# A change to a kernel

A Trainium2 kernel in Tile for eight cores. Each change is traced through the code before it is run; then its result is given, and at the end why.

## The inputs

From the reference program:

~~~python
D_MODEL = 1024
BATCH = 1
SEQ = 512
DEPTH = 1
HEAD_DIM = 64
RWKV_HEADS = 12
RWKV_WIDTH = RWKV_HEADS * HEAD_DIM
DECAY_LORA = 64
ICLR_LORA = 64
GATE_LORA = 128
ATTN_GROUPS = ((128, 1), (512, 4), (2048, 16))
HEADS_PER_GROUP = 4
ATTN_HEADS = HEADS_PER_GROUP * len(ATTN_GROUPS)
ATTN_WIDTH = ATTN_HEADS * HEAD_DIM
ATTN_OUT_WIDTH = HEADS_PER_GROUP * HEAD_DIM
ATTN_BLOCK = 128
ROPE_THETA = 10000.0
D_FF = -(-8 * D_MODEL // (3 * 256)) * 256
SHIFT_WIDTH = 3 * RWKV_WIDTH + DECAY_LORA + ICLR_LORA + GATE_LORA
IN_WIDTH = SHIFT_WIDTH + 3 * ATTN_WIDTH + 2 * D_MODEL
NORM_EPS = 1e-6
GN_EPS = 64e-5
kernel_name = "hybrid_rwkv7_dilated_attn_gated_block"
_drawn_inputs = setup_float32
def setup_float32(seed: int = 0) -> dict:
    key = jax.random.key(0)
    ks = iter(jax.random.split(key, 32))
    f32 = jnp.float32
    nrm = lambda shape, sc: jax.random.normal(next(ks), shape, f32) * sc
    L, D, RW = DEPTH, D_MODEL, RWKV_WIDTH
    return {
        "x": nrm((BATCH, SEQ, D), 1.0),
        "c": nrm((BATCH, D), 1.0),
        "w_ada": nrm((L, D, 6 * D), 0.5 * D ** -0.5),
        "b_ada": nrm((L, 6 * D), 0.02),
        "g_pre_mix": 1.0 + nrm((L, D), 0.05),
        "g_post_mix": 1.0 + nrm((L, D), 0.05),
        "w_in": nrm((L, D, IN_WIDTH), D ** -0.5),
        "mu_shift": jax.random.uniform(next(ks), (L, SHIFT_WIDTH), f32, 0.0, 1.0),
        "w0": jax.random.uniform(next(ks), (L, RW), f32, -5.0, -0.5),
        "w2": nrm((L, DECAY_LORA, RW), 0.1 * DECAY_LORA ** -0.5),
        "a0": nrm((L, RW), 0.5),
        "a2": nrm((L, ICLR_LORA, RW), 0.5 * ICLR_LORA ** -0.5),
        "g2": nrm((L, GATE_LORA, RW), GATE_LORA ** -0.5),
        "k_k": 0.85 + nrm((L, RW), 0.05),
        "k_a": 1.0 + nrm((L, RW), 0.05),
        "r_k": nrm((L, RWKV_HEADS, HEAD_DIM), 0.1),
        "lnx_w": 1.0 + nrm((L, RW), 0.05),
        "lnx_b": nrm((L, RW), 0.02),
        "w_a": nrm((L, RW, D), RW ** -0.5),
        "w_b": nrm((L, ATTN_OUT_WIDTH, D), ATTN_OUT_WIDTH ** -0.5),
        "w_out": nrm((L, D, D), D ** -0.5),
        "g_pre_ffn": 1.0 + nrm((L, D), 0.05),
        "g_post_ffn": 1.0 + nrm((L, D), 0.05),
        "w_ffn_in": nrm((L, D, 2 * D_FF), D ** -0.5),
        "w_ffn_out": nrm((L, D_FF, D), D_FF ** -0.5),
    }
def setup_float32(seed=0):
    import zlib
    import numpy as np
    out = dict(_drawn_inputs(seed))
    spreads = {}
    factors = {'g_post_mix': 3.384,
     'w2': 8.0,
     'k_k': 3.272,
     'k_a': 2.807,
     'lnx_w': 4.983,
     'lnx_b': 8.0,
     'g_pre_ffn': 2.806,
     'g_post_ffn': 4.11}
    for name, (base, spread) in spreads.items():
        noise = np.random.default_rng([zlib.crc32(name.encode()), seed]).standard_normal(out[name].shape)
        drawn = base * np.exp(spread * noise) if base else spread * noise
        out[name] = __import__('jax').numpy.asarray(drawn.astype(out[name].dtype))
    for name, factor in factors.items():
        out[name] = (out[name] * factor).astype(out[name].dtype)
    return out
def setup_inputs():
    return {k: jnp.asarray(v).astype(jnp.bfloat16) for k, v in setup_float32(0).items()}
~~~

## The kernel

This version passes the check below. Parts that the changes do not touch are left out, as marked.

~~~python
import numpy as np
import ml_dtypes
from concourse import mybir
import concourse.bass as bass
import concourse.tile as tile
AF = mybir.ActivationFunctionType
OP = mybir.AluOpType
BF = mybir.dt.bfloat16
F32 = mybir.dt.float32
U16 = mybir.dt.uint16
GROUPS = [list(range(8))]
LN2 = 0.6931471805599453
def input_shard_spec():
    return {}
def _consts():
    p = np.arange(128)[:, None]
    q = np.arange(128)[None, :]
    ident = (p == q).astype(np.float32)
    ones2 = (p // 64 == q // 64).astype(np.float32)
    pair = (p % 64 == q % 64).astype(np.float32)
    i2 = (p % 64 == np.arange(64)[None, :]).astype(np.float32)
    c64 = np.arange(64)[None, :]
# ... lines 23 to 25 left out
    cent = ident - ones2 / 64.0
    ca = np.concatenate([ident, ones2, ones2 / 64.0, pair / 1024.0, i2, up_s, lo_s, ones, cent], 1)
    inv = 10000.0 ** (-np.arange(32, dtype=np.float64) / 32)
    def rope(t):
        ang = t[..., None] * inv
        c, s = np.cos(ang), np.sin(ang)
        return np.concatenate([c, c], -1), np.concatenate([-s, s], -1)
    sa = np.arange(128)
    tk = 4 * sa[:, None] + np.arange(4)[None, :]
    cck, ssk = rope(tk.astype(np.float64))
    m = np.arange(128)
    NEG = -1e30
    m1 = np.where(m[None, :] <= m[:, None], 0.0, NEG)
    m2 = np.where((m[None, :] <= m[:, None]) & ((m[:, None] - m[None, :]) % 4 == 0), 0.0, NEG)
    cb = np.concatenate([cck.reshape(128, 256), ssk.reshape(128, 256), m1, m2], 1)
    co = []
    for par in range(2):
        to = 4 * m[:, None] + 2 * np.arange(2)[None, :] + par
        cco, sso = rope(to.astype(np.float64))
        keys = tk.T.reshape(-1)
        d = to[:, :, None] - keys[None, None, :]
        m0 = np.where((d >= 0) & (d <= 128), 0.0, NEG)
        co.append(np.concatenate([cco.reshape(128, 128), sso.reshape(128, 128), m0.reshape(128, 1024)], 1))
    b = lambda a: np.ascontiguousarray(a).astype(ml_dtypes.bfloat16)
    return b(ca), b(cb), b(np.stack(co))
def kernel(tc, ins, outs, dbg=None):
    nc = tc.nc
# ... lines 53 to 56 left out
    x = ins["x"][0]
    w_in = ins["w_in"][0].rearrange("(k p) n -> p k n", p=128)
    w_ada = ins["w_ada"][0].rearrange("(p k) n -> p k n", p=128)
    pid = nc.sync.partition_id()
    off = (pid // 2) * 192 + (pid % 2) * 64
    par = pid % 2
    jh = (pid // 2) * 64
    parp = nc.gpsimd.partition_id() % 2
    pidt = nc.tensor.partition_id()
    from contextlib import ExitStack
    with ExitStack() as es:
        sb = es.enter_context(tc.sbuf_pool(name="sb", bufs=1))
        ps = es.enter_context(tc.psum_pool(name="ps", bufs=4))
        pa = es.enter_context(tc.psum_pool(name="pa", bufs=4))
        TAGS = dict(h2a0="hTo", fa0="xn", rcv0="xt", rcv1="wao", fa1="wae", h2a1="xn", zg="lnn", part="hT", wf="wr", x1="P", prod="tw",
                    wo0="xt", wo1="xn", w2f="ada2", wb="ada1", h2n="sq", h2T="rn", mT="na", YTr="fk", yl0="yl0", su0="enP", su1="ta", su2="tg",
                    fo="kkn", jkz="jk", jkx="jk", jkf="jk", junk2="junk")
        def T(shape, dt, name, bufs=1):
            tag = TAGS.get(name, name)
            if name[:2] in ("Qn", "Sn"):
                tag, bufs = name[:3], 2
            if name[:3] == "tmp":
                tag, bufs = "tmp", 2
            if tag in ("junk", "jk"):
                bufs = 2
            return sb.tile(shape, dt, name=name, tag=tag, bufs=bufs)
        def PS(name):
            return ps.tile([128, 512], F32, name=name, tag="bank")
        def PA(name):
            return pa.tile([128, 512], F32, name=name, tag="abank")
        act = nc.scalar.activation
        pre0 = nc.scalar.preload_act_table_set("exp_and_others")
        crow = T([128, 8], BF, "crow")
        nc.sync.dma_start(crow[:], ins["c"][0].rearrange("(p k) -> p k", p=128))
        xt = T([128, 4, 1024], BF, "xt")
        xv = x.rearrange("(i p) d -> p i d", p=128)
        ada1 = T([128, 8, 256], BF, "ada1")
        rows = lambda n: ins[n][0].rearrange("(k p) -> k p", p=128)
        ca = T([128, 960], BF, "ca")
        prA = T([56, 128], BF, "prA")
# ... lines 97 to 108 left out
        def loads2():
# ... lines 110 to 113 left out
            nc.sync.dma_start(prB[3:5, :], mus[2304:2560].rearrange("(k p) -> k p", p=128))
            sl = lambda n: ins[n][0][bass.ds(off, 128)].unsqueeze(0)
            nc.sync.dma_start(prB[5:6, :], sl("w0"))
            nc.sync.dma_start(prB[6:7, :], sl("a0"))
# ... lines 118 to 126 left out
        ones2 = ca[:, 128:256]
# ... lines 128 to 134 left out
        b4 = lambda a: a.unsqueeze(1).broadcast_to([128, 4, 64])
        def ag(o, i, rep=None, rear=None):
            with tc.collective(replica_groups=GROUPS, shared_outs=[o], sems=1) as cc:
                (r,) = cc.sems
                inc = cc.remote_dma_broadcast_einops(o, i, remote_sem=r, repeat=rep, rearrange=rear)
                cc.wait_inc(r, inc, acquire=[o])
# ... lines 141 to 165 left out
        g2 = T([128, 128], BF, "g2")
# ... lines 167 to 202 left out
        WO = []
        def loads3():
            for n in range(2):
                w_ = T([128, 4, 1024], BF, "wo%d" % n)
                WO.append(w_)
                for q in range(2):
                    nc.sync.dma_start(w_[:, 2 * q:2 * q + 2, :], wov[n][:, 2 * q:2 * q + 2, :])
        def loads4():
            w2f = T([128, 3, 1024], BF, "w2f")
            nc.gpsimd.tensor_copy(w2f[:, 0:3, 0:1], YT[:, 0:3].unsqueeze(2))
            nc.sync.dma_start(w2f[:, 0, :], wfo[bass.ds(pid * 352, 128), :])
            nc.sync.dma_start(w2f[:, 1, :], wfo[bass.ds(pid * 352 + 128, 128), :])
            nc.sync.dma_start(w2f[0:96, 2, :], wfo[bass.ds(pid * 352 + 256, 96), :])
            return w2f
# ... lines 217 to 268 left out
        C = lambda r: prU[:, r:r + 1]
# ... lines 270 to 276 left out
        ET = mybir.EngineType
        mid = ExitStack()
        mid.enter_context(tc.manual_schedule(engines={ET.PE, ET.DVE, ET.Activation}))
        ck = lambda i: slice(128 * i, 128 * i + 128)
        HS = [slice(0, 64), slice(64, 128)]
        lo_, hi_ = HS
        c4 = lambda a: a.rearrange("p (c t) -> p c t", t=128)
        c6 = lambda a: a.rearrange("p (c t) -> p c t", t=64)
        mm = nc.tensor.matmul
        ve = nc.vector
        def proj_mm(s, pj=None, ks=range(8)):
            pj = pj or PS("pj")
            for k in ks:
                mm(pj[:], wr[:, k, 128 * s:128 * s + 128], hT[:, k, :], start=k == 0, stop=k == 7)
            return pj
        def proj_ev(s, pj):
            tmp = T([128, 514], BF, "tmp%d" % s)
            nc.gpsimd.memset(tmp[:, 0:1], 0.0)
            act(tmp[:, 1:513], pj[:], AF.Copy, scale=C(s))
            o = T([128, 512], BF, "shf%d" % s)
            ve.scalar_tensor_tensor(o[:], pj[:], omm[:, s:s + 1], tmp[:, 0:512], OP.mult, OP.add)
            return o
# ... lines 299 to 317 left out
        P = T([128, 512], F32, "P")
# ... lines 319 to 339 left out
        WC = T([128, 4], F32, "WC")
# ... lines 341 to 346 left out
        k2 = T([128, 512], BF, "k2")
# ... lines 348 to 352 left out
        AR = T([128, 4, 2, 128], BF, "AR")
        u1 = T([128, 512], BF, "u1")
        ve.tensor_mul(c4(u1[:]), c4(kk0[:]), exP[:, :, 0:128])
        bn = T([128, 512], BF, "bn")
        ve.tensor_mul(bn[:], na[:], rn[:])
        ve.tensor_mul(AR[:, :, 0, :], c4(u1[:]), c4(rn[:]))
        rT = proj_ev(0, pj0)
# ... lines 360 to 368 left out
        S0, N1, OFF = [], [], []
# ... lines 370 to 378 left out
        for jr in range(2):
            nc.gpsimd.tensor_copy(hTo[:, :, jr, :], hv[:, :, jr, :, bass.ds(parp, 1)].rearrange("p k m o -> p k (m o)"))
        QK = [T([128, 448], BF, "qk%d" % jr) for jr in range(2)]
        kv0 = T([128, 4, 128], BF, "kv0")
        gsend = T([128, 4, 256], BF, "gsend")
        POS, PST = {}, {}
        hr = lambda k, i: hT[:, k, :].rearrange("p (m i) -> p i m", i=4)[:, i]
        def own(jr, ks):
            if jr not in POS:
                POS[jr] = PA("po")
            for k in ks:
                mm(POS[jr][:, 0:448], hTo[:, k, jr, :], won[:, k, :], start=k == 0, stop=k == 7)
        def own_ev(jr):
            act(QK[jr][:], POS[jr][:, 0:448], AF.Copy)
            rope_q(jr)
        def kv(i):
            if "kv" not in PST:
                PST["kv"] = PA("pkv")
            for k in range(8):
                mm(PST["kv"][:, ck(i)], hr(k, i), wst[:, k, 0:128], start=k == 0, stop=k == 7)
        def kv_ev():
            act(kv0[:], c4(PST["kv"][:]), AF.Copy)
            rope_k()
        def gate(i, ks=range(8)):
            g_ = i // 2
            if g_ not in PST:
                PST[g_] = PA("pst")
            for k in ks:
                mm(PST[g_][:, 256 * (i % 2):256 * (i % 2) + 256], hr(k, i), wst[:, k, 128:384], start=k == 0, stop=k == 7)
        def gate_ev(g_):
            sl_ = slice(2 * g_, 2 * g_ + 2)
            act(gsend[:, sl_, :], PST[g_][:].rearrange("p (i f) -> p i f", f=256), AF.Tanh, scale=0.5)
            nc.gpsimd.tensor_scalar(gsend[:, sl_, :], gsend[:, sl_, :], 0.5, 0.5, OP.mult, OP.add)
        TOK, PTK = {}, {}
        def tok(n):
            src, rhs = {"Vtk": (lambda i: vT[:, ck(i)], cent), "Atk": (lambda i: AR[:, i, 0, :], ident),
                        "Ktk": (lambda i: ka[:, ck(i)], ident), "Btk": (lambda i: bn[:, ck(i)], ident)}[n]
            pt = PTK[n] = PA("ptk")
            for i in range(4):
                if n == "Vtk":
                    mm(pt[:, ck(i)], src(i), rhs, start=True, stop=True)
                else:
                    nc.tensor.transpose(pt[:].bitcast(BF)[:, ck(i)], src(i), rhs)
        def tok_ev(n):
            o = TOK[n] = T([128, 4, 128], BF, n)
            if n == "Vtk":
                act(o[:], c4(PTK[n][:]), AF.Copy)
            else:
                ve.tensor_copy(o[:], c4(PTK[n][:].bitcast(BF)[:, 0:512]))
        SC, PSC = {}, {}
        def scores(nme):
            lt, a = {"B0": (ka, 0), "B1": (ka, 1), "A1": (bn, 1)}[nme]
            pb_ = PSC[nme] = [PA("psc") for h in range(2)]
            for i in range(4):
                for h in range(2):
                    mm(pb_[h][:, ck(i)], lt[HS[h], ck(i)], AR[HS[h], i, a, :], start=True, stop=True)
        def scores_ev(nme):
            for h in range(2):
                m = T([128, 4, 128], BF, "%s%d" % (nme, h))
                act(m[:], c4(PSC[nme][h][:]), AF.Copy)
                nc.gpsimd.affine_select(m[:], m[:], pattern=[[0, 4], [1, 128]], compare_op=OP.is_gt if nme == "B0" else OP.is_ge, fill=0.0, base=0, channel_multiplier=-1)
                SC[nme, h] = m
        RH = [T([128, 4, 128], BF, "rh%d" % h) for h in range(2)]
        PL = []
        def rhs_(h):
            pl = PA("pl")
            PL.append(pl)
            for i in range(4):
                mm(pl[:, 64 * i:64 * i + 64], SC["B0", h][:, i, :], TOK["Vtk"][:, i, 64 * h:64 * h + 64], start=True, stop=True)
        def rhs_ev():
            for h in range(2):
                act(RH[h][:, :, 0:64], c6(PL[h][:, 0:256]), AF.Copy)
        def rhs_cp():
            for h in range(2):
                nc.gpsimd.tensor_copy(RH[h][:, :, 64:128], TOK["Atk"][:, :, 64 * h:64 * h + 64])
        gt = T([128, 512], BF, "gt")
        bv = T([128, 512], BF, "bv")
        sg = T([128, 512], BF, "sg")
        rkk = T([128, 512], BF, "rkk")
        PB = {}
        def bonus():
            pgr = pg8[:].rearrange("p r t -> p (r t)")
            tmp = T([128, 514], BF, "tmp4")
            nc.gpsimd.memset(tmp[:, 0:1], 0.0)
            ve.tensor_scalar_mul(tmp[:, 1:513], pgr, C(4))
            pg = T([128, 512], BF, "shf4")
            ve.scalar_tensor_tensor(pg[:], pgr, omm[:, 4:5], tmp[:, 0:512], OP.mult, OP.add)
            def nxt():
                tg = T([128, 512], BF, "tg")
                actA(tg[:], pg[:], AF.Tanh, scale=0.5)
                nc.gpsimd.tensor_scalar(sg[:], tg[:], 0.5, 0.5, OP.mult, OP.add)
            return nxt
        def bonus_rkk():
            ve.scalar_tensor_tensor(rkk[:], rT[:], C(9), k2[:], OP.mult, OP.mult)
        def bonus_mm(n):
            PB[n] = PA("pb")
            mm(PB[n][:], ones2 if n == "b" else g2[:], (rkk if n == "b" else sg)[:], start=True, stop=True)
        def bonus_ev():
            ve.tensor_tensor(bv[:], PB["b"][:], vT[:], OP.mult)
            act(gt[:], PB["g"][:], AF.Copy)
            def nxt():
                ve.scalar_tensor_tensor(bv[:], bv[:], C(11), gt[:], OP.add, OP.mult)
            return nxt
        sm2 = T([128, 4], F32, "sm2")
        smb = T([128, 8, 4], F32, "smb")
        PM2 = []
        def mod2(i):
            if i == 0:
                PM2.append(PA("pm2"))
                nc.tensor.transpose(PM2[0][:].bitcast(BF)[:, 128:152], prC[:], ident[0:24, 0:24])
            for k in range(8):
                mm(PM2[0][:, i:i + 1], ada2[:, k, 128 * i:128 * i + 128], cT[:, k:k + 1], start=k == 0, stop=k == 7)
        def mod2_ev():
            ve.tensor_copy(prV[:], PM2[0][:].bitcast(BF)[:, 128:152])
            ve.tensor_copy(sm2[:], PM2[0][:, 0:4])
            ag(smb[:], sm2[:], rep="R p f -> S p R f")
        rowb = []
        vec = T([128, 4, 8], BF, "vec")
        PRW = []
        def rows_v():
            md = T([128, 32], F32, "md")
            ve.tensor_add(md[:], smb[:].rearrange("p r f -> p (r f)"), prT[:, 16:48])
            ve.tensor_mul(vec[:, 0, :], md[:, 0:8], prV[:, 0:8])
            ve.scalar_tensor_tensor(vec[:, 1, :], md[:, 16:24], 1.0, prV[:, 8:16], OP.add, OP.mult)
            ve.tensor_copy(vec[:, 2, :], md[:, 8:16])
            ve.tensor_mul(vec[:, 3, :], md[:, 24:32], prV[:, 16:24])
        def rows_mm(v):
            pr2 = PA("prow")
            PRW.append(pr2)
            for j in range(4):
                for h in range(2):
                    mm(pr2[64 * h:64 * h + 64, ck(j)], vec[:, v, 4 * h + j:4 * h + j + 1].broadcast_to([128, 64]), ident, start=True, stop=True)
        def rows_ev(v):
            rb = T([128, 512], BF, "row%d" % v)
            act(rb[:], PRW[v][:], AF.Copy)
            rowb.append(rb)
        cck = c6(cb[:, 0:256])
        ssk = c6(cb[:, 256:512])
        cco = c6(co[:, 0:128])
        sso = c6(co[:, 128:256])
        k0r = T([128, 4, 64], BF, "k0r")
        k0T = T([64, 4, 128], BF, "k0T")
        V0d = T([128, 4, 2, 64], BF, "V0d")
        OT = T([128, 8, 2, 16], BF, "OT")
        QR, VO, QT, PMS, PTS = {}, {}, {}, {}, {}
        def gate_send():
            Gt = T([128, 8, 128], BF, "Gt")
            with tc.collective(replica_groups=GROUPS, shared_outs=[Gt[:]], sems=1) as cc:
                (r,) = cc.sems
                inc = 0
                for h in range(2):
                    inc += cc.remote_dma_broadcast_einops(Gt[64 * h:64 * h + 64], gsend[:, :, 128 * h:128 * h + 128], remote_sem=r, rearrange="R (S a) i f -> S (a i) R f")
                cc.wait_inc(r, inc, acquire=[Gt[:]])
            return Gt
        def rope_k():
            eng = nc.gpsimd
            k0t = T([128, 4, 64], BF, "k0t")
            eng.tensor_tensor(k0t[:], kv0[:, :, 0:64], cck, OP.mult)
            for hf in range(2):
                eng.tensor_tensor(k0r[:, :, 32 * hf:32 * hf + 32], kv0[:, :, 32 - 32 * hf:64 - 32 * hf], ssk[:, :, 32 * hf:32 * hf + 32], OP.mult)
            eng.tensor_tensor(k0r[:], k0r[:], k0t[:], OP.add)
            for dd in range(2):
                eng.tensor_copy(V0d[:, :, dd, :], kv0[:, :, 64:128])
        def rope_q(jr):
# ... lines 543 to 549 left out
            for hf in range(2):
                eng.tensor_tensor(qr[:, :, 32 * hf:32 * hf + 32], qv[:, :, 32 - 32 * hf:64 - 32 * hf], bc(sso[:, jr, 32 * hf:32 * hf + 32], 32), OP.mult)
            eng.tensor_tensor(qr[:], qr[:], qt[:], OP.add)
            Vo = T([128, 2, 2, 64], BF, "Vo%d" % jr)
            for dd in range(2):
                nc.gpsimd.tensor_copy(Vo[:, :, dd, :], c6(qk[:, 320:448]))
            QR[jr], VO[jr] = qr, Vo
        PAT = {}
        def att_k0():
            pk = PAT["k"] = PA("pk")
            for i in range(4):
                nc.tensor.transpose(pk[:].bitcast(BF)[0:64, ck(i)], k0r[:, i, :], ident)
        def att_k0_ev():
            ve.tensor_copy(k0T[:], c4(PAT["k"][:].bitcast(BF)[0:64, 0:512]))
        def att_q(jr):
            pq_ = PAT["q"] = PA("pqT")
            for hh in range(5):
                nc.tensor.transpose(pq_[:].bitcast(BF)[0:64, ck(hh)], QR[jr][:, hh, :], ident)
        def att_q_ev(jr):
            QT[jr] = T([64, 5, 128], BF, "qT%d" % jr)
            ve.tensor_copy(QT[jr][:], c4(PAT["q"][:].bitcast(BF)[0:64, 0:640]))
        def att_s(jr):
            qT = QT[jr]
            s0 = PAT["s0"] = PA("s0")
            mm(s0[:], qT[:, 0, :], k0T[:].rearrange("p i t -> p (i t)"), start=True, stop=False)
            mm(s0[:], ident, co[:, 256 + 512 * jr:768 + 512 * jr], start=False, stop=True)
            s1 = PAT["s1"] = PA("s1")
            mm(s1[:, 0:256], ident, cb[:, 512:768], start=True, stop=False, skip_group_check=True)
            mm(s1[:, 0:128], qT[:, 1, :], qT[:, 3, :], start=False, stop=False, skip_group_check=True)
            mm(s1[:, 128:256], qT[:, 2, :], qT[:, 4, :], start=False, stop=True, skip_group_check=True)
        def att_s_ev(jr):
            s0, s1 = PAT["s0"], PAT["s1"]
            mx = T([128, 4], F32, "mx%d" % jr)
            ve.reduce_max(mx[:, 0:1], s0[:], axis=mybir.AxisListType.X)
            ve.reduce_max(mx[:, 1:2], s1[:, 0:256], axis=mybir.AxisListType.X)
            ve.tensor_scalar(mx[:, 3:4], mx[:, 0:1], mx[:, 1:2], -0.125, OP.max, OP.mult)
            def nxt():
                Pm = T([128, 768], BF, "Pm%d" % jr)
                sm_ = T([128, 4], F32, "sum%d" % jr)
                act(Pm[:, 0:512], s0[:], AF.Exp, scale=0.125, bias=mx[:, 3:4], accum_out=sm_[:, 0:1])
                act(Pm[:, 512:768], s1[:, 0:256], AF.Exp, scale=0.125, bias=mx[:, 3:4], accum_out=sm_[:, 1:2])
                def nxt2():
                    ve.tensor_add(sm_[:, 2:3], sm_[:, 0:1], sm_[:, 1:2])
                    ve.reciprocal(sm_[:, 3:4], sm_[:, 2:3])
                    nc.gpsimd.tensor_scalar(Pm[:], Pm[:], sm_[:, 3:4], 0.0, OP.mult, OP.add)
                    PMS[jr] = Pm
                return nxt2
            return nxt
        def att_pt(jr):
            pPT = PAT["pt"] = PA("pPT")
            for b_ in range(6):
                nc.tensor.transpose(pPT[:].bitcast(BF)[:, ck(b_)], PMS[jr][:, ck(b_)], ident)
        def att_pt_ev(jr):
            PTS[jr] = T([128, 6, 128], BF, "PT%d" % jr)
            ve.tensor_copy(PTS[jr][:], c4(PAT["pt"][:].bitcast(BF)[:, 0:768]))
        def att_pv(jr):
            pO = PAT["o"] = PA("pO")
            for b_ in range(6):
                mm(pO[:, 0:128], V0d[:, b_] if b_ < 4 else VO[jr][:, b_ - 4], PTS[jr][:, b_, :], start=b_ == 0, stop=b_ == 5)
        def att_pv_ev(jr):
            act(OT[:, :, jr, :], PAT["o"][:, 0:128].rearrange("p (s m) -> p s m", m=16), AF.Copy)
        pend = []
        def L(f, *a):
            return lambda: f(*a)
        def flush():
            todo = list(pend)
            pend.clear()
            for f in todo:
                r = f()
                if callable(r):
                    pend.append(r)
        def step(pe, ev, fpe=(), fev=()):
            pe()
            ev()
            flush()
            for f in fpe:
                f()
            pend.extend(fev)
        gate(0)
        gate(1, range(4))
        pA0 = [PS("pA0") for h in range(2)]
        pN0 = [PA("pN0") for h in range(2)]
        for i in range(4):
            for u in range(2):
                for h in range(2):
                    mm(pA0[h][HS[u], 64 * i:64 * i + 64], bn[HS[h], 128 * i + 64 * u:128 * i + 64 * u + 64], AR[HS[h], i, 0, HS[u]], start=True, stop=True)
        for i in range(4):
            for u in range(2):
                for h in range(2):
                    mm(pN0[h][HS[u], 64 * i:64 * i + 64], AR[HS[h], i, 0, HS[u]], bn[HS[h], 128 * i + 64 * u:128 * i + 64 * u + 64], start=True, stop=True)
        for i in range(4):
            for h in range(2):
                mm(pA0[h][lo_, 256 + 64 * i:320 + 64 * i], bn[HS[h], 128 * i:128 * i + 64], AR[HS[h], i, 0, hi_], start=True, stop=True)
        gate(1, range(4, 8))
        for h in range(2):
            ve.copy_predicated(S0[h][:], b4(mUp), c6(pA0[h][:, 0:256]))
            ve.copy_predicated(N1[h][:], b4(mLo), c6(pN0[h][:, 0:256]))
        def off_ev():
            for h in range(2):
                act(OFF[h][:], c6(pA0[h][lo_, 256:512]), AF.Copy)
        def ar1_ev():
            ve.tensor_mul(AR[:, :, 1, :], c4(rT[:]), exP[:, :, 1:129])
        PRE = {}
        def pre_ln():
            nc.scalar.preload_act_table_set("natural_log_exp_and_others")
        pend.extend([off_ev, L(gate_ev, 0), ar1_ev])
        h4, h8 = range(4), range(4, 8)
        GT = []
        fills = [
            ([L(gate, 2)], []),
            ([L(scores, "B0"), L(tok, "Vtk")], [bonus, L(scores_ev, "B0"), L(tok_ev, "Vtk")]),
            ([L(gate, 3, h4)], [bonus_rkk]),
            ([L(gate, 3, h8)], [L(gate_ev, 1), lambda: GT.append(gate_send())]),
            ([L(tok, "Atk"), L(scores, "A1")], [L(tok_ev, "Atk"), rhs_cp, L(scores_ev, "A1")]),
            ([L(rhs_, 0), L(rhs_, 1), L(kv, 0)], [rhs_ev]),
            ([L(scores, "B1"), L(kv, 1)], [L(scores_ev, "B1")]),
            ([L(kv, 2), L(kv, 3)], [kv_ev]),
            ([L(mod2, 0), L(mod2, 1), L(mod2, 2), L(mod2, 3), L(tok, "Ktk")], [mod2_ev, L(tok_ev, "Ktk"), pre_ln]),
            ([L(tok, "Btk"), L(own, 0, h4)], [L(tok_ev, "Btk")]),
        ]
        cur = list(S0)
        for lev in range(5):
            qn = [T([128, 4, 64], BF, "Qn%d%d" % (h, lev)) for h in range(2)]
            sn = [T([128, 4, 64], BF, "Sn%d%d" % (h, lev)) for h in range(2)]
            pq, px = [], []
            def prod(dst, nme, l_, r_):
                for h in range(2):
                    p_ = PS(nme)
                    dst.append(p_)
                    for i in range(4):
                        for u in range(2):
                            mm(p_[HS[u], 64 * i:64 * i + 64], l_[h][HS[u], i, :], r_[h][HS[u], i, :], start=True, stop=True)
            def evq():
                for h in range(2):
                    act(qn[h][:], c6(pq[h][:, 0:256]), AF.Copy)
            def evx():
                for h in range(2):
                    ve.scalar_tensor_tensor(sn[h][:], cur[h][:], 2.0, c6(px[h][:, 0:256]), OP.mult, OP.add)
            step(lambda: prod(pq, "pq", cur, N1), evq, *fills[2 * lev])
            step(lambda: prod(px, "px", qn, cur), evx, *fills[2 * lev + 1])
            cur = sn
        ZX = [T([128, 4, 128], BF, "zx%d" % h) for h in range(2)]
        RR = [T([128, 4, 128], BF, "rr%d" % h) for h in range(2)]
        WQ = T([128, 3, 128], BF, "WQ")
        Pbd = T([128, 2, 128], BF, "Pbd")
        nc.gpsimd.memset(WQ[:], 0.0)
        nc.gpsimd.memset(Pbd[:], 0.0)
        G = T([128, 3, 128], BF, "G")
        M = {}
        def pe_pz():
            M["z"] = [PS("pz") for h in range(2)]
            for h in range(2):
                for i in range(4):
                    mm(M["z"][h][lo_, ck(i)], cur[h][lo_, i, :], RH[h][lo_, i, :], start=True, stop=True)
        def ev_pz():
            act(ZX[0][lo_], c4(M["z"][0][lo_, :]), AF.Copy)
            ve.tensor_copy(ZX[1][lo_], c4(M["z"][1][lo_, :]))
        def pe_p2():
            M["2"] = [PS("p2") for h in range(2)]
            for h in range(2):
                for i in range(4):
                    mm(M["2"][h][hi_, ck(i)], OFF[h][:, i, :], ZX[h][lo_, i, :], start=True, stop=True)
        def ev_p2():
            for h in range(2):
                ve.tensor_tensor(RR[h][hi_], c4(M["2"][h][hi_, :]), RH[h][hi_], OP.add)
        def pe_p3():
            M["3"] = [PS("p3") for h in range(2)]
            for h in range(2):
                for i in range(4):
                    mm(M["3"][h][hi_, ck(i)], cur[h][hi_, i, :], RR[h][hi_, i, :], start=True, stop=True)
        def ev_p3():
            act(ZX[0][hi_], c4(M["3"][0][hi_, :]), AF.Copy)
            ve.tensor_copy(ZX[1][hi_], c4(M["3"][1][hi_, :]))
        def pe_tr():
            Vtk, Ktk, Btk = TOK["Vtk"], TOK["Ktk"], TOK["Btk"]
            pqw = M["qw"] = PS("pqw")
            pP = M["P"] = PS("pP")
            for h in range(2):
                hs = HS[h]
                for i in range(3):
                    mm(pqw[hs, 64 * i:64 * i + 64], Ktk[:, i, hs], Vtk[:, i, hs], start=True, stop=False)
                    mm(pqw[hs, 64 * i:64 * i + 64], Btk[:, i, hs], ZX[h][:, i, 0:64], start=False, stop=True)
                for i in range(1, 3):
                    mm(pP[hs, 64 * (i - 1):64 * i], ident[hs, hs], i2[hs, :], start=True, stop=False)
                    mm(pP[hs, 64 * (i - 1):64 * i], ZX[h][:, i, 64:128], Btk[:, i, hs], start=False, stop=True)
        def ev_tr():
            for h in range(2):
                hs = HS[h]
                ve.tensor_tensor(WQ[hs, :, hs], c6(M["qw"][hs, 0:192]), WC[hs, 0:3].unsqueeze(2).broadcast_to([64, 3, 64]), OP.mult)
                act(Pbd[hs, :, hs], c6(M["P"][hs, 0:128]), AF.Copy)
        def pe_G():
            pG = M["G"] = PS("pG")
            for i in range(1, 4):
                for h in range(2):
                    mm(pG[HS[h], 128 * (i - 1):128 * i], ZX[h][:, i, 64:128], SC["A1", h][:, i, :], start=True, stop=True)
        def ev_G():
            ve.tensor_tensor(G[:], c4(M["G"][:, 0:384]), AR[:, 1:4, 1, :], OP.add)
        S = [None]
        def pe_S(i):
            if i == 1:
                S.append(WQ[:, 0, :])
            M["S"] = PS("pS")
            mm(M["S"][:, 0:128], Pbd[:, i - 1, :], S[i], start=True, stop=True)
        def ev_S(i):
            s_ = T([128, 128], BF, "St%d" % i)
            ve.scalar_tensor_tensor(s_[:], M["S"][:, 0:128], WC[:, i:i + 1], WQ[:, i, :], OP.mult, OP.add)
            S.append(s_[:])
        YT = T([128, 512], BF, "YT")
        PY = {}
        def pe_y(g, u):
            if g not in PY:
                PY[g] = PS("py")
            py, i = PY[g], 2 * g + u
            o = slice(128 * u, 128 * u + 128)
            for h in range(2):
                hs = HS[h]
                mm(py[hs, o], TOK["Vtk"][:, i, hs], SC["B1", h][:, i, :], start=True, stop=False, skip_group_check=True)
                mm(py[hs, o], ZX[h][:, i, 0:64], SC["A1", h][:, i, :], start=False, stop=i == 0, skip_group_check=True)
            if i > 0:
                mm(py[:, o], S[i], G[:, i - 1, :], start=False, stop=True, skip_group_check=True)
        YW, YQ, YL, YR = [], [], [], []
        def ev_y(g):
            py = PY[g]
            cs_ = slice(256 * g, 256 * g + 256)
            ysq = T([128, 256], BF, "ysq%d" % g)
            act(ysq[:], py[:, 0:256], AF.Square)
            YQ.append(ysq)
            yw = T([128, 256], BF, "yw%d" % g)
            ve.scalar_tensor_tensor(yw[:], py[:, 0:256], C(10), gt[:, cs_], OP.mult, OP.mult)
            YW.append(yw)
        def pe_gn(g):
            M["v", g] = PS("pvr")
            mm(M["v", g][:, 0:256], ones64, YQ[g][:], start=True, stop=True)
        def ev_gn(g):
            cs_ = slice(256 * g, 256 * g + 256)
            yl = T([128, 256], F32, "yl%d" % g)
            act(yl[:], M["v", g][:, 0:256], AF.Ln, bias=cn[:, 9:10])
            rs = T([128, 256], BF, "rs%d" % g)
            act(rs[:], yl[:], AF.Exp, scale=-0.5)
            ve.tensor_mul(YW[g][:], YW[g][:], rs[:])
            ve.tensor_add(YT[:, cs_], YW[g][:], bv[:, cs_])
        def nop():
            pass
        step(pe_pz, ev_pz, [L(own, 0, h8)], [L(own_ev, 0)])
        step(pe_p2, ev_p2, [L(att_k0), L(own, 1, h4)], [att_k0_ev])
        step(pe_p3, ev_p3, [L(own, 1, h8)], [L(own_ev, 1)])
        step(pe_tr, ev_tr, [pe_G, L(bonus_mm, "b"), L(bonus_mm, "g")], [ev_G, bonus_ev])
        step(L(pe_S, 1), L(ev_S, 1), [L(att_q, 0)], [L(att_q_ev, 0)])
        step(L(pe_S, 2), L(ev_S, 2), [L(pe_y, 0, 0), L(att_s, 0)], [L(att_s_ev, 0)])
        step(L(pe_y, 0, 1), L(ev_y, 0))
        step(L(pe_y, 1, 0), nop)
        step(L(pe_y, 1, 1), L(ev_y, 1))
        step(L(pe_gn, 0), L(ev_gn, 0), [L(att_q, 1)], [L(att_q_ev, 1)])
        step(L(pe_gn, 1), L(ev_gn, 1), [], [])
        YTr = T([128, 8, 64], BF, "YTr")
        ag(YTr[:], YT[:].rearrange("p (s t) -> p s t", t=64), rear="R p S f -> S p R f")
        w2f = loads4()
        rows_v()
        step(L(att_s, 1), nop, [L(att_pt, 0)], [L(att_s_ev, 1)])
        step(L(rows_mm, 0), L(att_pt_ev, 0), [L(att_pv, 0)], [])
        step(nop, L(att_pv_ev, 0), [L(rows_mm, 1)], [L(rows_ev, 0)])
        step(nop, nop, [L(rows_mm, 2)], [L(rows_ev, 1)])
        preR = nc.scalar.preload_act_table_set("abs_reciprocal_sqrt_and_small")
        actR = act
        step(L(att_pt, 1), L(att_pt_ev, 1))
        step(L(att_pv, 1), L(att_pv_ev, 1))
        flush()
        OTr = T([128, 8, 32], BF, "OTr")
        ag(OTr[:], OT[:].rearrange("p s j m -> p s (j m)"), rear="R p S f -> S p R f")
        OTn = T([128, 2, 64], BF, "OTn")
        for h in range(2):
            hs = HS[h]
            for pr_ in range(2):
                for jp in range(2):
                    nc.gpsimd.tensor_copy(OTn[hs, jp, :].rearrange("p (m j r) -> p j m r", j=2, r=2)[:, :, :, pr_],
                                          OTr[hs, 2 * (2 * jp + h) + pr_, :].rearrange("p (j m) -> p j m", j=2))
        rows_mm(3)
        rows_ev(2)
        rows_ev(3)
        gmr, gsr, shr, gfr = rowb
        Gt = GT[0]
        mid.close()
        nc.gpsimd.memset(wao[0:64], 0.0)
        pairf = T([128, 128], F32, "pairf")
        nc.gpsimd.tensor_copy(pairf[:], pairb)
        GA2 = T([128, 4, 128], BF, "GA2")
        GB2 = T([128, 4, 128], BF, "GB2")
        for n in range(2):
            nc.gpsimd.tensor_copy(GA2[64 * n:64 * n + 64], Gt[0:64, 4 * n:4 * n + 4, :])
            nc.gpsimd.tensor_copy(GB2[64 * n:64 * n + 64], Gt[64:128, 4 * n:4 * n + 4, :])
        GA2 = GA2[:].rearrange("p r f -> p (r f)")
        GB2 = GB2[:].rearrange("p r f -> p (r f)")
        cc2 = lambda c_: slice(256 * c_, 256 * c_ + 256)
        es.enter_context(tc.manual_schedule(engines={ET.PE, ET.DVE, ET.Activation}))
        def warm(rhs, n):
            pw_ = PA("warm")
            for q in range(n):
                nc.tensor.matmul(pw_[:], ident, rhs, start=True, stop=True)
        mga = T([128, 512], BF, "prb")
        mg = T([128, 512], BF, "mg")
        mT = T([128, 4, 128], BF, "mT")
        pYa = [PS("pYa0"), PS("pYa1")]
        for c_ in range(2):
            for sl_ in range(8):
                w = (wae if sl_ % 2 == 0 else wao)[:, sl_ // 2]
                for n in range(2):
                    o = 512 * n + 256 * c_
                    nc.tensor.matmul(pYa[c_][64 * n:64 * n + 64, 0:256], YTr[:, sl_, :], w[:, o:o + 256], start=sl_ == 0, stop=sl_ == 7)
            nc.vector.tensor_tensor(mga[:, cc2(c_)], pYa[c_][:, 0:256], GA2[:, cc2(c_)], OP.mult)
        pYb = [PS("pYb0"), PS("pYb1")]
        for c_ in range(2):
            for j in range(2):
# ... lines 862 to 866 left out
        for c_ in range(2):
            pmt = PA("pmt")
            pmb = pmt[:].bitcast(BF)
            for jj in range(2):
                nc.tensor.transpose(pmb[:, ck(jj)], mg[:, ck(2 * c_ + jj)], ident)
            act(mT[:, 2 * c_:2 * c_ + 2, :], pmb[:, 0:256].rearrange("p (k t) -> p k t", t=128), AF.Copy)
        pZ = [PS("pZ0"), PS("pZ1")]
        for j in range(4):
# ... lines 875 to 880 left out
        def rms_sq(src, st, tag):
            for c_ in range(2):
                jk = T([128, 256], BF, "jk" + tag)
                act(jk[:], src(c_), AF.Square, accum_out=st[:, c_:c_ + 1])
        def rms_rstd(st, tag, f):
            pst_ = PA("pst" + tag)
            for c_ in range(2):
                nc.tensor.matmul(pst_[:, 0:1], pairf[:], st[:, c_:c_ + 1], start=c_ == 0, stop=c_ == 1)
            return f(st[:, 3:4], pst_[:, 0:1], AF.Abs_reciprocal_sqrt, bias=cn[:, 10:11])
# ... lines 890 to 921 left out
        MS = (128, 128, 96)
        PU = [PS("pu%d" % mt) for mt in range(3)]
        PG = [PA("pgf%d" % mt) for mt in range(3)]
        for c_ in range(2):
            for mt in range(3):
                M = MS[mt]
# ... lines 928 to 931 left out
        for mt in range(3):
            M = MS[mt]
# ... lines 934 to 939 left out
        def actF(*a, **k):
            with tc.issue_after(preF.ins):
                return act(*a, **k)
# ... lines 943 to 945 left out
        PFS = {}
        def pf_mm(g, mts):
            c_, h, i = g
            if g not in PFS:
                PFS[g] = (PS if i % 2 == 0 else PA)("pf")
            for mt in mts:
                M = MS[mt]
                lt = fT[0:M, mt, :].rearrange("p (m i) -> p i m", i=4)[:, i]
                o = 512 * h + 256 * c_
                nc.tensor.matmul(PFS[g][:, 0:256], lt, w2f[0:M, mt, o:o + 256], start=mt == 0, stop=mt == 2)
# ... lines 956 to 996 left out
~~~

## The check

Each version is built for the chip and then run in the instruction-level simulator with its race detector on. The run must end, and the outputs must be finite and agree with the reference within bounds. A version can fail by a data race, a semaphore race, a deadlock, NaN or inf, wrong values, a read of memory that it has not written, or a refusal by the build. The simulator fills memory that was never written with NaN and refuses most reads of bytes that still belong to an earlier tile. Tile gives a tile its slot at its first write; tiles of one tag take their slots in the order in which the code first writes them, while other ready work may be reordered; a deadlock over slots is found when the kernel is built.

## Change 1, to the kernel above

~~~diff
--- before.py
+++ after.py
@@ -66,8 +66,14 @@
     from contextlib import ExitStack
     with ExitStack() as es:
         sb = es.enter_context(tc.sbuf_pool(name="sb", bufs=1))
-        ps = es.enter_context(tc.psum_pool(name="ps", bufs=4))
         pa = es.enter_context(tc.psum_pool(name="pa", bufs=4))
+        psx = [tc.psum_pool(name="ps0", bufs=4)]
+        ps = [psx[0].__enter__()]
+        def swap_ps(name, bufs):
+            if psx[0] is not None:
+                psx[0].__exit__(None, None, None)
+            psx[0] = tc.psum_pool(name=name, bufs=bufs)
+            ps[0] = psx[0].__enter__()
         TAGS = dict(h2a0="hTo", fa0="xn", rcv0="xt", rcv1="wao", fa1="wae", h2a1="xn", zg="lnn", part="hT", wf="wr", x1="P", prod="tw",
                     wo0="xt", wo1="xn", w2f="ada2", wb="ada1", h2n="sq", h2T="rn", mT="na", YTr="fk", yl0="yl0", su0="enP", su1="ta", su2="tg",
                     fo="kkn", jkz="jk", jkx="jk", jkf="jk", junk2="junk")
@@ -81,7 +87,9 @@
                 bufs = 2
             return sb.tile(shape, dt, name=name, tag=tag, bufs=bufs)
         def PS(name):
-            return ps.tile([128, 512], F32, name=name, tag="bank")
+            return ps[0].tile([128, 512], F32, name=name, tag="bank")
+        def PW(name):
+            return ps[0].tile([128, 2, 512], F32, name=name, tag="wide")
         def PA(name):
             return pa.tile([128, 512], F32, name=name, tag="abank")
         act = nc.scalar.activation
@@ -435,7 +443,10 @@
         def scores_ev(nme):
             for h in range(2):
                 m = T([128, 4, 128], BF, "%s%d" % (nme, h))
-                act(m[:], c4(PSC[nme][h][:]), AF.Copy)
+                if h == 0:
+                    act(m[:], c4(PSC[nme][h][:]), AF.Copy)
+                else:
+                    ve.tensor_copy(m[:], c4(PSC[nme][h][:]))
                 nc.gpsimd.affine_select(m[:], m[:], pattern=[[0, 4], [1, 128]], compare_op=OP.is_gt if nme == "B0" else OP.is_ge, fill=0.0, base=0, channel_multiplier=-1)
                 SC[nme, h] = m
         RH = [T([128, 4, 128], BF, "rh%d" % h) for h in range(2)]
@@ -455,6 +466,8 @@
         bv = T([128, 512], BF, "bv")
         sg = T([128, 512], BF, "sg")
         rkk = T([128, 512], BF, "rkk")
+        ones2r = T([128, 128], BF, "ones2r")
+        nc.gpsimd.tensor_scalar(ones2r[:], ones2, C(9), 0.0, OP.mult, OP.add)
         PB = {}
         def bonus():
             pgr = pg8[:].rearrange("p r t -> p (r t)")
@@ -469,10 +482,10 @@
                 nc.gpsimd.tensor_scalar(sg[:], tg[:], 0.5, 0.5, OP.mult, OP.add)
             return nxt
         def bonus_rkk():
-            ve.scalar_tensor_tensor(rkk[:], rT[:], C(9), k2[:], OP.mult, OP.mult)
+            nc.gpsimd.tensor_tensor(rkk[:], rT[:], k2[:], OP.mult)
         def bonus_mm(n):
             PB[n] = PA("pb")
-            mm(PB[n][:], ones2 if n == "b" else g2[:], (rkk if n == "b" else sg)[:], start=True, stop=True)
+            mm(PB[n][:], ones2r[:] if n == "b" else g2[:], (rkk if n == "b" else sg)[:], start=True, stop=True)
         def bonus_ev():
             ve.tensor_tensor(bv[:], PB["b"][:], vT[:], OP.mult)
             act(gt[:], PB["g"][:], AF.Copy)
@@ -591,7 +604,10 @@
                 def nxt2():
                     ve.tensor_add(sm_[:, 2:3], sm_[:, 0:1], sm_[:, 1:2])
                     ve.reciprocal(sm_[:, 3:4], sm_[:, 2:3])
-                    nc.gpsimd.tensor_scalar(Pm[:], Pm[:], sm_[:, 3:4], 0.0, OP.mult, OP.add)
+                    if jr == 0:
+                        nc.gpsimd.tensor_scalar(Pm[:], Pm[:], sm_[:, 3:4], 0.0, OP.mult, OP.add)
+                    else:
+                        ve.tensor_scalar_mul(Pm[:], Pm[:], sm_[:, 3:4])
                     PMS[jr] = Pm
                 return nxt2
             return nxt
@@ -629,6 +645,7 @@
         gate(1, range(4))
         pA0 = [PS("pA0") for h in range(2)]
         pN0 = [PA("pN0") for h in range(2)]
+        pOf = PA("pOf")
         for i in range(4):
             for u in range(2):
                 for h in range(2):
@@ -639,14 +656,14 @@
                     mm(pN0[h][HS[u], 64 * i:64 * i + 64], AR[HS[h], i, 0, HS[u]], bn[HS[h], 128 * i + 64 * u:128 * i + 64 * u + 64], start=True, stop=True)
         for i in range(4):
             for h in range(2):
-                mm(pA0[h][lo_, 256 + 64 * i:320 + 64 * i], bn[HS[h], 128 * i:128 * i + 64], AR[HS[h], i, 0, hi_], start=True, stop=True)
+                mm(pOf[lo_, 256 * h + 64 * i:256 * h + 64 * i + 64], bn[HS[h], 128 * i:128 * i + 64], AR[HS[h], i, 0, hi_], start=True, stop=True)
         gate(1, range(4, 8))
         for h in range(2):
             ve.copy_predicated(S0[h][:], b4(mUp), c6(pA0[h][:, 0:256]))
             ve.copy_predicated(N1[h][:], b4(mLo), c6(pN0[h][:, 0:256]))
         def off_ev():
             for h in range(2):
-                act(OFF[h][:], c6(pA0[h][lo_, 256:512]), AF.Copy)
+                act(OFF[h][:], c6(pOf[lo_, 256 * h:256 * h + 256]), AF.Copy)
         def ar1_ev():
             ve.tensor_mul(AR[:, :, 1, :], c4(rT[:]), exP[:, :, 1:129])
         PRE = {}
@@ -657,37 +674,39 @@
         GT = []
         fills = [
             ([L(gate, 2)], []),
-            ([L(scores, "B0"), L(tok, "Vtk")], [bonus, L(scores_ev, "B0"), L(tok_ev, "Vtk")]),
-            ([L(gate, 3, h4)], [bonus_rkk]),
-            ([L(gate, 3, h8)], [L(gate_ev, 1), lambda: GT.append(gate_send())]),
-            ([L(tok, "Atk"), L(scores, "A1")], [L(tok_ev, "Atk"), rhs_cp, L(scores_ev, "A1")]),
+            ([L(scores, "B0"), L(tok, "Vtk")], [L(scores_ev, "B0"), L(L, tok_ev, "Vtk"), bonus_rkk]),
+            ([L(gate, 3)], [L(gate_ev, 1), bonus]),
+            ([L(tok, "Atk"), L(scores, "A1")], [L(tok_ev, "Atk"), rhs_cp, L(scores_ev, "A1"), lambda: GT.append(gate_send())]),
             ([L(rhs_, 0), L(rhs_, 1), L(kv, 0)], [rhs_ev]),
             ([L(scores, "B1"), L(kv, 1)], [L(scores_ev, "B1")]),
             ([L(kv, 2), L(kv, 3)], [kv_ev]),
-            ([L(mod2, 0), L(mod2, 1), L(mod2, 2), L(mod2, 3), L(tok, "Ktk")], [mod2_ev, L(tok_ev, "Ktk"), pre_ln]),
-            ([L(tok, "Btk"), L(own, 0, h4)], [L(tok_ev, "Btk")]),
+            ([L(own, 0, h4), L(tok, "Ktk")], [L(tok_ev, "Ktk")]),
+            ([L(own, 0, h8)], [L(own_ev, 0)]),
+            ([L(tok, "Btk"), L(mod2, 0), L(mod2, 1), L(mod2, 2), L(mod2, 3)], [L(tok_ev, "Btk"), mod2_ev]),
         ]
+        swap_ps("ps1", 2)
         cur = list(S0)
+        w2_ = lambda a: a[:].rearrange("p (b i) t -> p b (i t)", b=2)
         for lev in range(5):
             qn = [T([128, 4, 64], BF, "Qn%d%d" % (h, lev)) for h in range(2)]
             sn = [T([128, 4, 64], BF, "Sn%d%d" % (h, lev)) for h in range(2)]
             pq, px = [], []
             def prod(dst, nme, l_, r_):
                 for h in range(2):
-                    p_ = PS(nme)
+                    p_ = PW(nme)
                     dst.append(p_)
-                    for i in range(4):
-                        for u in range(2):
-                            mm(p_[HS[u], 64 * i:64 * i + 64], l_[h][HS[u], i, :], r_[h][HS[u], i, :], start=True, stop=True)
+                    for i, u in ((0, 0), (2, 1), (1, 0), (3, 1), (2, 0), (0, 1), (3, 0), (1, 1)):
+                        mm(p_[HS[u], i // 2, 64 * (i % 2):64 * (i % 2) + 64], l_[h][HS[u], i, :], r_[h][HS[u], i, :], start=True, stop=True)
             def evq():
                 for h in range(2):
-                    act(qn[h][:], c6(pq[h][:, 0:256]), AF.Copy)
+                    act(w2_(qn[h]), pq[h][:, :, 0:128], AF.Copy)
             def evx():
                 for h in range(2):
-                    ve.scalar_tensor_tensor(sn[h][:], cur[h][:], 2.0, c6(px[h][:, 0:256]), OP.mult, OP.add)
+                    ve.scalar_tensor_tensor(w2_(sn[h]), w2_(cur[h]), 2.0, px[h][:, :, 0:128], OP.mult, OP.add)
             step(lambda: prod(pq, "pq", cur, N1), evq, *fills[2 * lev])
             step(lambda: prod(px, "px", qn, cur), evx, *fills[2 * lev + 1])
             cur = sn
+        swap_ps("ps2", 4)
         ZX = [T([128, 4, 128], BF, "zx%d" % h) for h in range(2)]
         RR = [T([128, 4, 128], BF, "rr%d" % h) for h in range(2)]
         WQ = T([128, 3, 128], BF, "WQ")
@@ -790,30 +809,28 @@
             ve.tensor_add(YT[:, cs_], YW[g][:], bv[:, cs_])
         def nop():
             pass
-        step(pe_pz, ev_pz, [L(own, 0, h8)], [L(own_ev, 0)])
-        step(pe_p2, ev_p2, [L(att_k0), L(own, 1, h4)], [att_k0_ev])
-        step(pe_p3, ev_p3, [L(own, 1, h8)], [L(own_ev, 1)])
-        step(pe_tr, ev_tr, [pe_G, L(bonus_mm, "b"), L(bonus_mm, "g")], [ev_G, bonus_ev])
-        step(L(pe_S, 1), L(ev_S, 1), [L(att_q, 0)], [L(att_q_ev, 0)])
-        step(L(pe_S, 2), L(ev_S, 2), [L(pe_y, 0, 0), L(att_s, 0)], [L(att_s_ev, 0)])
-        step(L(pe_y, 0, 1), L(ev_y, 0))
-        step(L(pe_y, 1, 0), nop)
-        step(L(pe_y, 1, 1), L(ev_y, 1))
-        step(L(pe_gn, 0), L(ev_gn, 0), [L(att_q, 1)], [L(att_q_ev, 1)])
-        step(L(pe_gn, 1), L(ev_gn, 1), [], [])
+        step(pe_pz, ev_pz, [L(att_k0), L(own, 1, h4)], [att_k0_ev])
+        step(pe_p2, ev_p2, [L(own, 1, h8)], [L(own_ev, 1)])
+        step(pe_p3, ev_p3, [L(bonus_mm, "b"), L(bonus_mm, "g")], [bonus_ev, L(L, pre_ln)])
+        step(pe_tr, ev_tr, [pe_G, L(att_q, 0)], [L(att_q_ev, 0)])
+        step(L(pe_S, 1), lambda: (ev_S(1), ev_G()), [L(pe_y, 0, 0)], [])
+        step(L(pe_S, 2), L(ev_S, 2), [L(pe_y, 0, 1), L(pe_y, 1, 0), L(att_s, 0)], [])
+        step(L(pe_y, 1, 1), lambda: (ev_y(0), ev_y(1)), [], [])
+        step(lambda: (pe_gn(0), pe_gn(1)), lambda: (ev_gn(0), ev_gn(1)), [L(att_q, 1)], [L(att_q_ev, 1), L(att_s_ev, 0)])
         YTr = T([128, 8, 64], BF, "YTr")
         ag(YTr[:], YT[:].rearrange("p (s t) -> p s t", t=64), rear="R p S f -> S p R f")
         w2f = loads4()
         rows_v()
-        step(L(att_s, 1), nop, [L(att_pt, 0)], [L(att_s_ev, 1)])
-        step(L(rows_mm, 0), L(att_pt_ev, 0), [L(att_pv, 0)], [])
-        step(nop, L(att_pv_ev, 0), [L(rows_mm, 1)], [L(rows_ev, 0)])
-        step(nop, nop, [L(rows_mm, 2)], [L(rows_ev, 1)])
-        preR = nc.scalar.preload_act_table_set("abs_reciprocal_sqrt_and_small")
-        actR = act
+        flush()
+        step(L(att_s, 1), nop, [], [L(att_s_ev, 1)])
+        step(nop, nop, [L(rows_mm, 0)], [L(rows_ev, 0)])
+        step(L(att_pt, 0), L(att_pt_ev, 0), [L(att_pv, 0)], [L(att_pv_ev, 0)])
+        step(L(rows_mm, 1), nop, [L(rows_mm, 2)], [L(rows_ev, 1)])
         step(L(att_pt, 1), L(att_pt_ev, 1))
         step(L(att_pv, 1), L(att_pv_ev, 1))
         flush()
+        preR = nc.scalar.preload_act_table_set("abs_reciprocal_sqrt_and_small")
+        actR = act
         OTr = T([128, 8, 32], BF, "OTr")
         ag(OTr[:], OT[:].rearrange("p s j m -> p s (j m)"), rear="R p S f -> S p R f")
         OTn = T([128, 2, 64], BF, "OTn")
@@ -828,6 +845,7 @@
         rows_ev(3)
         gmr, gsr, shr, gfr = rowb
         Gt = GT[0]
+        es.callback(lambda: psx[0].__exit__(None, None, None))
         mid.close()
         nc.gpsimd.memset(wao[0:64], 0.0)
         pairf = T([128, 128], F32, "pairf")
~~~

### Trace

1. The diff, in order.
   - `ps` becomes a list holding `ps0`. `swap_ps` closes the current pool and opens another. `PW` makes `[128, 2, 512]` F32 tiles of tag `wide`.
   - `scores_ev`: h = 1 is evacuated on the Vector engine.
   - `ones2r` (256 bytes per partition) is added. `bonus_rkk` moves to GpSimd without `C(9)`, and `bonus_mm("b")` uses `ones2r`.
   - `nxt2`: the jr = 1 scaling moves to the Vector engine.
   - `pOf`: one `abank` tile now holds the off-diagonal blocks of both heads, and `off_ev` reads it.
   - `fills` is reordered. `ps1` with 2 wide buffers serves the levels, and `prod`, `evq` and `evx` use two banks per tile. `ps2` follows with 4 buffers.
   - The tail steps are reordered. `preR` moves after the last flush, and `es.callback` closes the last pool.

2. PSUM space. `pa` takes 4 banks and `ps0` 4, in all 8. A wide tile is 2 × 512 × 4 = 4096 bytes, which is two banks, so `ps1` takes 2 × 2 = 4. `ps2` takes 4 again. Each pool closes before the next opens, so the total stays at 8.

3. Does anything from `ps0` get read after its exit? `pA0` is read by `copy_predicated(S0[h]...)` before `swap_ps("ps1", 2)`. `off_ev` is deferred past the swap, but it now reads `pOf`, which is in `pa`. `bonus` reads `pg8` later, and its creation is not printed; its "p r t" view was not altered. Nothing printed from `ps0` crosses the swap. `psx[0].__exit__` for `ps2` runs through `es` before `pa` closes, so the nesting order holds.

4. Wide indexing. The (i, u) list is (0,0), (2,1), (1,0), (3,1), (2,0), (0,1), (3,0), (1,1): all eight pairs once. Block i goes to bank `i // 2`, columns `64 * (i % 2)`. `w2_` turns [128, 4, 64] into [128, 2, 128] with b = i // 2 and the same inner order. `px[h][:, :, 0:128]` has the same shape and is wholly written. `evx` has one PSUM input, within the Trainium skill's limit of one PSUM tensor input to a Vector instruction.

5. Bonus arithmetic. `mm` contracts over p: ones2[p, m]·C(9)[p]·r[p]·k2[p]. Moving the per-partition factor into the stationary operand keeps the sum. `ones2r` is written before `bonus_mm`, and `rkk` is written at the flush of step 2. GpSimd touches only SBUF here. The definition of `prU` behind `C` is left out.

6. Fill order by trips, with `abank` slots of 4.
   - At the start the tiles are PST[0], two `pN0` and `pOf`, in all 4. Trip 0 flushes `off_ev` and `gate_ev(0)` before `gate(2)` takes a slot.
   - Trip 1 adds two `psc` and one `ptk` beside PST[1], in all 4; `pN0`, `pOf` and PST[0] are free by then.
   - Trip 2 flushes `scores_ev("B0")`. `L(L, tok_ev, "Vtk")` returns a callable, so `tok_ev` runs in trip 3 ahead of `gate_ev(1)`.
   - Trip 4 flushes the tanh of `bonus`, `tok_ev("Atk")`, `rhs_cp`, A1 and `gate_send`; `rhs_` then finds `SC["B0"]` and `TOK["Vtk"]`.
   - Trip 7 takes `po` and `ptk`, and trip 9 takes `ptk` and `pm2`. `own_ev(0)` runs in trip 9. No slot wait turns on a later instruction.

7. Tail. `pe_tr` needs `TOK["Btk"]`, which the flush of the `pe_pz` step sets. `pe_S(1)` writes `pS` beside `pG` before `ev_G`; with `pqw`, `pP`, `pG` and `pS` that is 4 `bank` tiles, and the earlier ones are evacuated. `pe_y(0, 1)` reads `S[1]` and `G[:, 0]`, `pe_y(1, 0)` reads `S[2]`, and `pe_y(1, 1)` reads `S[3]` after `ev_S(2)`. `att_s(0)` follows `att_q_ev(0)`. `att_s_ev(0)` is called in the bare `flush()` before `att_s(1)` replaces `PAT["s0"]`, so its locals hold the right tiles. For `att_s(1)`, two old score tiles stay live, one slot is free, and `att_q_ev(1)` has released `pqT`, so two slots exist. The jr = 1 exponentials run in the flush of the `att_pt(0)` step, and `PMS[1]` is set in the flush of the `rows_mm(1)` step, ahead of `att_pt(1)`. `preR` comes after both. The collectives keep their order: gate, mod2, YT, OT.

8. Tile positions in the wide products. u = 0 reads rows 0-63 and writes partitions 0-63; u = 1 reads rows 64-127 and writes 64-127. Two such writes may meet in one bank, as (3,1) then (2,0) in bank 1, but their quadrants are disjoint. The skill page on PSUM reports collisions by bank × quadrant, so this place is no worse than the removed loop, whose eight writes all went to one bank.

9. Does `pOf` keep that separation? The line is `mm(pOf[lo_, 256 * h + 64 * i:256 * h + 64 * i + 64], bn[HS[h], ...], AR[HS[h], i, 0, hi_], ...)`.
   - i = 0, h = 0: rows 0-63, output partitions 0-63, columns 0-63.
   - i = 0, h = 1: rows 64-127, output partitions 0-63, columns 256-319.
   - i = 2 alternates columns 128-191 and 384-447. i = 3 ends with columns 192-255 and 448-511.

   So consecutive matmuls come from row tiles 0 and 64 and write the same bank and the same quadrants 0 and 1. The removed line wrote `pA0[h]`, one bank per head, so each row tile had its own bank.

10. Can anything order those writes? Both are on the tensor queue with no reader between them, so no data dependence adds a wait. The Trainium skill's PSUM page says that different row tiles may not access one bank at the same time, that software must keep them apart, and that two writes from different row tiles of one tiling mode into one bank × quadrant raise a collision, with error 1004 at four or more fp32 columns. The columns here number 64. The skill's TensorE page says that matmuls of distinct row groups run concurrently, with starts about 4 ns apart. Issue order thus leaves them overlapping. The tile framework gives two tensor instructions only queue order, which does not suffice across row tiles of one tiling mode.

11. Other places for the same pattern. `scores` keeps `pb_[h]` per head; `pN0[h]` and `pA0[h]` hold one row tile each. `pe_p2` uses rows 0-63 only, with a bank per head. `pe_tr` separates the heads by output partitions. Only `pOf` mixes row tiles of one tiling mode in one bank × quadrant.

12. Weighing. The pools, slots, fill order and arithmetic close. The one fault found is the pair of row tiles in `pOf`, which recurs at every i on every schedule, before any later value is checked. What remains uncertain is whether the detector reports tensor-against-tensor overlap. The forecast is a PSUM bank conflict at the `pOf` matmuls.

Verdict before the run: it fails with a data race (chance of passing: 36 in 100).

### Result

The version failed with a data race.

~~~text
concourse.bass_interp.WorkerRaceCondition: Worker process crashed during simulation: 1 (exit code 1), 3 (exit code 1), 4 (exit code 1)
Worker 1 raised bass_rust.PsumBankConflict: PSUM bank conflict (core 0): PE WRITE(pOf_499) and the earlier PE WRITE(pOf_499) both use PSUM bank 1, partitions 0-31, and nothing orders them: the earlier instruction is PE instruction #290 and engine PE is only synchronized with PE instructions through #184. PSUM collision: two Tensor Engine matmuls from different row tiles (stationary operands at SBUF partitions 0 and 64, tiling mode 64x64) write the same PSUM bank quadrant (partitions 0-63 and 0-63) without ordering. The PE array runs different row tiles of one tiling mode concurrently; on trn2  [cut]
Prior Instruction I-532 :  PE Matmult out=[dt.float32@pOf_499_set:[[512, 64], [1, 64]]] in=[dt.bfloat16@AR_431_set+64:[[1024, 64], [1, 64]], dt.bfloat16@bn_434_set:[[512, 64], [1, 64]]] start_tensor_calc=True stop_tensor_calc=True tile_size=(64, 64) tile_position=(0, 0) ldweights=False  layer=timed_kernel
Current Instruction I-533 :  PE Matmult out=[dt.float32@pOf_499_set+256:[[512, 64], [1, 64]]] in=[dt.bfloat16@AR_431_set+65600:[[1024, 64], [1, 64]], dt.bfloat16@bn_434_set+32768:[[512, 64], [1, 64]]] start_tensor_calc=True stop_tensor_calc=True tile_size=(64, 64) tile_position=(64, 0) ldweights=False  layer=timed_kernel
Prior Instruction Traceback:
File "kernel.py", line 659, in kernel
mm(pOf[lo_, 256 * h + 64 * i:256 * h + 64 * i + 64], bn[HS[h], 128 * i:128 * i + 64], AR[HS[h], i, 0, hi_], start=True, stop=True)
Current Instruction Traceback:
File "kernel.py", line 659, in kernel
mm
~~~

## Trying a fix

Steps 9 and 10 of the trace already found this fault. The message names prior I-532 (h = 0, SBUF rows 0) and current I-533 (h = 1, rows 64, output `+256`) at i = 0, both in PSUM bank 1. A repair needs one bank per head that outlives `swap_ps`; `pN0[h]` has columns 256 to 511 free.

~~~diff
--- before.py
+++ after.py
@@ -646,5 +646,4 @@
         pA0 = [PS("pA0") for h in range(2)]
         pN0 = [PA("pN0") for h in range(2)]
-        pOf = PA("pOf")
         for i in range(4):
             for u in range(2):
@@ -657,5 +656,5 @@
         for i in range(4):
             for h in range(2):
-                mm(pOf[lo_, 256 * h + 64 * i:256 * h + 64 * i + 64], bn[HS[h], 128 * i:128 * i + 64], AR[HS[h], i, 0, hi_], start=True, stop=True)
+                mm(pN0[h][lo_, 256 + 64 * i:320 + 64 * i], bn[HS[h], 128 * i:128 * i + 64], AR[HS[h], i, 0, hi_], start=True, stop=True)
         gate(1, range(4, 8))
         for h in range(2):
@@ -664,5 +663,5 @@
         def off_ev():
             for h in range(2):
-                act(OFF[h][:], c6(pOf[lo_, 256 * h:256 * h + 256]), AF.Copy)
+                act(OFF[h][:], c6(pN0[h][lo_, 256:512]), AF.Copy)
         def ar1_ev():
             ve.tensor_mul(AR[:, :, 1, :], c4(rT[:]), exP[:, :, 1:129])
~~~

Each `pN0[h]` bank now takes writes only from row tile `HS[h]`, and its pool `pa` stays open past the swap, so the deferred `off_ev` may still read it. The blocks fill columns 256 to 511, disjoint from the N1 blocks, and `abank` needs one tile fewer. `off_ev` still precedes `gate(2)`. The main risk is a later fault that the early stop hid, in the pool swaps, the reordered tail or left-out lines. The printed ones hold on recount, so a pass is likelier. Chance of passing: 77 in 100.

The patched version passed the check.

The run confirms that moving the off-diagonal blocks to `pN0[h]` removes the conflict, and that no later fault stops this check; the patched version was not run on a chip. The patch cures the fault. It gives up the separate tile `pOf`: `off_ev` on ScalarE and the N1 copy on VectorE now read the same banks, but not at the same time, since `evq` precedes `off_ev` on ScalarE and waits for products that read N1. "A repair needs one bank per head" is too strict: disjoint quadrants would also do.

## Why change 1 failed

The rule that decides the case is in the Trainium skill's PSUM page and in the message: different row tiles of one tiling mode run concurrently and may not write the same bank × quadrant unordered, even at disjoint columns. Before the change, `pA0[h][lo_, ...]` gave each head a bank of its own, fed by one row tile.

A chip is harmed too: the skill reports error 1004, as measured, for such writes at four or more fp32 columns.

The trace in hindsight. The forecast was right, and steps 9 and 10 decided it. The result settles step 12's doubt: the detector does report tensor-against-tensor overlap across row tiles. The patched version keeps the pool swaps, wide tiles, reordered fills and tail, and they pass this check with it; what steps 3 and 6 say of `pOf` no longer applies to it. The failing version did reach the simulation, so the build found no slot deadlock with `pOf` either. Step 11's finding that `pN0[h]` holds one row tile is what the repair relies on. Steps 3 and 5 rested partly on left-out lines, the creation of `pg8` and the definition of `prU`, and said so.

To carry over. When matmul outputs that had one PSUM bank per head are packed into a shared bank, check for each pair which SBUF rows feed it and which output partitions it writes: different row tiles of one tiling mode that write the same bank and quadrant with nothing to order them collide even at disjoint columns.
